# A change to a kernel

A Trainium2 kernel in Tile. Each change is traced through the code before it is run; then its result is given, and at the end why.

## The inputs

From the reference program:

~~~python
D_MODEL = 1024
BATCH = 1
SEQ = 256
DEPTH = 1
GRID_W = 64
CTX_LEN = 256
MLA_HEADS = 8
MLA_NOPE = 64
MLA_ROPE = 32
MLA_QK = MLA_NOPE + MLA_ROPE
MLA_V = 64
Q_LORA = 384
KV_LORA = 256
NA_HEADS = 8
NA_DIM = 64
NA_WIN_H = 8
NA_WIN_W = 16
MIX_WIDTH = MLA_HEADS * MLA_V + NA_HEADS * NA_DIM
Q_COLS = Q_LORA + NA_HEADS * NA_DIM
KV_COLS = KV_LORA + MLA_ROPE + 2 * NA_HEADS * NA_DIM
N_GROUPS = 4
EXPERTS_PER_GROUP = 4
N_EXPERTS = N_GROUPS * EXPERTS_PER_GROUP
TOP_K_IN_GROUP = 2
D_EXPERT = 512
Q_BLOCK = 128
ROPE_THETA = 10000.0
NORM_EPS = 1e-6
MASK_VALUE = -1e30
CHUNK = 64
D_MIX = D_MODEL
HEAD_DIM = 64
N_HEADS_A = 8
N_HEADS_B = 8
D_A = N_HEADS_A * HEAD_DIM
D_B = N_HEADS_B * HEAD_DIM
SG_BLOCK = 128
D_FF = 2816
CONV_W = 3
EPS = 1e-6
D_IN = 2 * D_A + 3 * D_B + N_HEADS_B
_drawn_inputs = setup_inputs
def setup_inputs(seed=0):
    out = dict(first_inputs(seed))
    for name, value in second_inputs(seed + 1).items():
        if name != "x":
            out[name + "_2"] = value
    return out
def setup_inputs(seed=0):
    import zlib
    import numpy as np
    out = dict(_drawn_inputs(seed))
    spreads = {}
    factors = {'b_mod': 2.728,
     'norm_attn_g': 8.0,
     'norm_ffn_g': 4.956,
     'q_a_norm_g': 8.0,
     'kv_a_norm_g': 8.0,
     'na_rel_bias': 4.467,
     'b_router_group': 8.0,
     'b_router_expert': 8.0,
     'norm_mix_g_2': 3.508,
     'sg_ln_g_2': 7.938,
     'norm_ffn_g_2': 11.191,
     'b_conv_2': 22.955,
     'norm_final_g_2': 21.554,
     'sg_b_2': 3.254}
    for name, (base, spread) in spreads.items():
        noise = np.random.default_rng([zlib.crc32(name.encode()), seed]).standard_normal(out[name].shape)
        drawn = base * np.exp(spread * noise) if base else spread * noise
        out[name] = __import__('jax').numpy.asarray(drawn.astype(out[name].dtype))
    for name, factor in factors.items():
        out[name] = (out[name] * factor).astype(out[name].dtype)
    return out
~~~

## The kernel

This version passes the check below. Parts that the changes do not touch are left out, as marked.

~~~python
import math
from contextlib import ExitStack
import numpy as np
import concourse.bass as bass
import concourse.tile as tile
from concourse import mybir
F32 = mybir.dt.float32
F32R = mybir.dt.float32r
I32 = mybir.dt.int32
AF = mybir.ActivationFunctionType
OP = mybir.AluOpType
AX = mybir.AxisListType
PSUM = bass.MemoryType.PSUM
P = 128
D = 1024
KD = 8
T = 256
# ... lines 18 to 23 left out
BW = 127
class Cols:
    def __init__(self):
        self.at, self.parts, self.n = {}, [], 0
# ... lines 28 to 32 left out
        self.at[name] = (self.n, self.n + a.shape[1])
# ... lines 34 to 37 left out
def _consts():
    c = Cols()
    f = np.float32
    c.add("ident", np.eye(P, dtype=f))
# ... lines 42 to 51 left out
    c.add("win", np.where(ok, 0.0, NEG).astype(f))
# ... lines 53 to 69 left out
    g = 2048 // (k * P)
    return a.reshape(m // g, g, P, k * P).transpose(0, 2, 1, 3).reshape(m // g, P, 2048)
def _kmaj(w):
    k, n = w.shape[0] // P, w.shape[1]
    g = 2048 // n
    return w.reshape(k // g, g, P, n).transpose(0, 2, 1, 3).reshape(k // g, P, 2048)
# ... lines 76 to 81 stand in the diff
def layout(i):
    g = {k: np.asarray(v) for k, v in i.items()}
    out = {}
    out["consts"] = _consts().array()
    v = Cols()
    cc = np.stack([g["c"][0], g["c_ctx"]], axis=-1)
    v.add("cond", cc.reshape(KD, P, 2).transpose(1, 0, 2))
    v.add("b_mod", _col(g["b_mod"][0]))
    for n in ("norm_attn_g", "norm_ffn_g", "q_a_norm_g", "kv_a_norm_g", "norm_mix_g_2", "norm_ffn_g_2"):
# ... lines 91 to 110 left out
    uq = g["w_uq"][0].reshape(3, P, 768).transpose(1, 0, 2).reshape(P, 2304)
# ... lines 112 to 126 left out
    out["relb"] = np.tile(rb.reshape(1, -1), (64, 1))
# ... lines 128 to 150 left out
def build(tc, xT, cT, consts, vec, wmod, wA, relb, wE, wC, sgw, sgb, sgln, gfin, out, dbg=None):
# ... lines 152 to 154 left out
    mm = nc.tensor.matmul
    dbg = dbg or {}
    def dump(name, ap):
        if name in dbg:
            nc.sync.dma_start(dbg[name], ap)
    with ExitStack() as top:
        def pool(st, name, bufs=1, side="left", **kw):
            return st.enter_context(tc.tile_pool(name=name, bufs=bufs, side=side, reuse_waits="tile", **kw))
        cp = pool(top, "cp")
        wp = pool(top, "wp", bufs=WPB)
# ... lines 165 to 170 stand in the diff
        C = cp.tile([P, consts.shape[1]], F32, name="C")
        nc.gpsimd.dma_start(V, vec)
        nc.gpsimd.dma_start(C, consts)
        ones = cp.tile([P, P], F32, name="ones")
        nc.vector.memset(ones, 1.0)
        eps = cp.tile([P, 1], F32, name="eps")
        nc.vector.memset(eps, EPS)
        def vv(name):
            a, b = vat[name]
            return V[:, a:b]
        def cst(name, rows=P):
            a, b = cat[name]
            return C[:rows, a:b]
        ident = cst("ident")
        cnt = [0]
        def nm_(base):
            cnt[0] += 1
            return f"{base}{cnt[0]}"
        def bank():
            return psp.tile([P, 512], F32, name=nm_("b"), tag="b")
# ... lines 191 to 193 left out
        def queue(d):
            if last[0] is not None:
                tc.add_manual_dep(d.ins, last[0].ins.name, order_only, reason="loads in order")
            last[0] = d
            return d
        def load(src, n=2048, pl=None):
            t = (pl or rawp).tile([P, 2048], F32, name=nm_("raw"), tag="raw")
            queue(nc.sync.dma_start(t[:, :n], src[:, :n]))
            return t
        splitpools = [wp]
        turn = [0]
        def split(src, n=2048, pl=None):
            raw = load(src, n, pl)
            out = []
            for a in range(0, n, 1024):
                b = min(a + 1024, n)
                pl = splitpools[turn[0] % len(splitpools)]
                turn[0] += 1
                h = pl.tile([P, 1024], F32R, name=nm_("wh"), tag="wh")
                l = pl.tile([P, 1024], F32R, name=nm_("wl"), tag="wl")
                nc.scalar.copy(h[:, : b - a], raw[:, a:b])
                nc.vector.tensor_sub(l[:, : b - a], raw[:, a:b], h[:, : b - a])
                out.append((h, l))
            return out
        def pairhl(name):
            return (ho.tile([P, KD, T], F32R, name=name + "H", tag="tH"), ho.tile([P, KD, T], F32R, name=name + "L", tag="tL"))
        def mm3(ps, a, b, start, stop):
            (ah, al), (bh, bl) = a, b
            mm(ps, ah, bh, start=start, stop=False)
            mm(ps, ah, bl, start=False, stop=False)
            mm(ps, al, bh, start=False, stop=stop)
# ... lines 225 to 227 left out
        def square_sum(acc_, m, src, pl, tag):
            if m == 0:
                nc.scalar.activation(acc_, src, AF.Square)
            else:
                sq = pl.tile([P, acc_.shape[-1]], F32, name=nm_("sq"), tag=tag)
                nc.scalar.activation(sq, src, AF.Square)
                nc.vector.tensor_add(acc_, acc_, sq)
        def rstd_cols(sums, n, col):
            nb = sums.shape[-1] // P
            pc = bank()
            for b in range(nb):
                mm(pc[:, b:b + 1], sums[:, b * P:(b + 1) * P], ones[:, 0:1], start=True, stop=True)
            nc.scalar.activation(col, pc[:, :nb], AF.Sqrt, bias=eps, scale=1.0 / n)
            nc.vector.reciprocal(col, col)
        def spread(col):
            nb = col.shape[-1]
            pb = bank()
            for b in range(nb):
                mm(pb[:, b * P:(b + 1) * P], col[:, b:b + 1].to_broadcast([P, P]), ident, start=True, stop=True)
            return pb
        sr = ExitStack()
        with ExitStack() as sa:
            ap = pool(sa, "ap")
            big = pool(sr, "big", bufs=BIG, side="right")
            def bigt(shape, name, dt=F32):
                n = int(np.prod(shape[1:]))
                t = big.tile([P, 2048], dt, name=name, tag="raw")
                t = t[:shape[0], :n]
                if len(shape) == 3:
                    return t.rearrange("p (a b) -> p a b", a=shape[1])
                if len(shape) == 4:
                    return t.rearrange("p (a b c) -> p a b c", a=shape[1], b=shape[2])
                return t
            mod = ap.tile([P, 16, 2], F32, name="mod")
            mod2 = cp.tile([P, 32], F32, name="mod2")
# ... lines 263 to 271 stand in the diff
                    nc.tensor.transpose(pt[:, i * P:(i + 1) * P], rows[:, i * P:(i + 1) * P], ident)
                src = pt.rearrange("p (i j w) -> p j i w", i=4, w=32)[:, :, :, 0:r]
                nc.vector.tensor_copy(dst.rearrange("p (j i) r -> p j i r", i=4), src)
            def mod_step(i):
                raw = load(wmod[8 + i])
                sc = sil[:, i % 8, 0:1]
                if i % 8 == 0:
# ... lines 279 to 296 stand in the diff
                CX = load(cT.rearrange("p k t -> p (k t)")).rearrange("p (k t) -> p k t", k=KD)
                sums = pp.tile([P, 512], F32, name="sumsA")
                for k in range(KD):
                    square_sum(sums[:, :T], k, X[:, k], pr, "sq")
                    square_sum(sums[:, T:], k, CX[:, k], pr, "sq")
                col = pp.tile([P, 4], F32, name="colA")
                rstd_cols(sums, D, col)
                pb = spread(col)
                xn = [bigt([P, 4, 512], f"xn{i}") for i in range(2)]
                for k in range(KD):
                    d = xn[k // 4][:, k % 4]
                    nc.vector.tensor_mul(d[:, :T], X[:, k], pb[:, :T])
                    nc.vector.tensor_mul(d[:, T:], CX[:, k], pb[:, T:])
                pm = bank()
                for k in range(KD):
                    raw = load(wmod[k])
                    for j in range(4):
                        mm(pm[32 * j:32 * j + 2], sil[:, k, :], raw[:, j * 512:(j + 1) * 512], start=k == 0, stop=k == KD - 1)
                rows = ap.tile([P, 512], F32, name="rows", tag="rows")
                nc.vector.memset(rows, 0.0)
                for j in range(4):
                    nc.vector.tensor_copy(rows[32 * j:32 * j + 2], pm[32 * j:32 * j + 2])
                modcols(rows, mod, 2)
                nc.vector.tensor_add(mod, mod, vv("b_mod")[:, 0:16].unsqueeze(2).to_broadcast([P, 16, 2]))
                G = pp.tile([P, KD, 2], F32, name="G")
                nc.vector.scalar_tensor_tensor(G, mod[:, 8:16], 1.0, vv("norm_attn_g").unsqueeze(2).to_broadcast([P, KD, 2]),
                                               op0=OP.add, op1=OP.mult)
                hHt = [bigt([P, 4, 512], f"hH{i}", F32R) for i in range(2)]
                hLt = [bigt([P, 4, 512], f"hL{i}", F32R) for i in range(2)]
                hH = [hHt[k // 4][:, k % 4] for k in range(KD)]
                hL = [hLt[k // 4][:, k % 4] for k in range(KD)]
                for k in range(KD):
                    d = xn[k // 4][:, k % 4]
                    nc.vector.tensor_scalar(d[:, :T], d[:, :T], G[:, k, 0:1], mod[:, k, 0:1], op0=OP.mult, op1=OP.add)
                    nc.gpsimd.tensor_scalar(d[:, T:], d[:, T:], G[:, k, 1:2], mod[:, k, 1:2], op0=OP.mult, op1=OP.add)
                    nc.scalar.copy(hH[k], d)
                    nc.vector.tensor_sub(hL[k], d, hH[k])
                def proj(hl, o, n, width=P):
                    ps = bank()
                    h, l = hl
                    for k in range(KD):
# ... lines 338 to 369 stand in the diff
                nc.vector.tensor_mul(kr[0:32, 0:T], ps[0:32, 0:T], rt[0:32])
                nc.vector.tensor_mul(t1, ps[32:64, 0:T], rt[32:64])
                nc.vector.tensor_add(kr[0:32, 0:T], kr[0:32, 0:T], t1)
                nc.vector.tensor_copy(kr[0:32, T:], ps[0:32, T:])
                for h in range(8):
                    nc.gpsimd.tensor_copy(KM[h // 4][64:96, h % 4], kr[0:32])
                nc.gpsimd.memset(NQ, 0.0)
                pv = [bank() for _ in range(4)]
                for c in range(4):
# ... lines 379 to 384 stand in the diff
                        s = slice(kk * 512, (kk + 1) * 512)
                        for b in range(4):
                            tb = slice(b * P, (b + 1) * P)
                            mm3(pv[b], (hH[k][:, tb], hL[k][:, tb]), (h[:, s], l[:, s]), k == 0, k == KD - 1)
                for b in range(4):
                    nc.scalar.copy(NV[:, b], pv[b])
                for c in range(2):
                    for j, hl in enumerate(split(wA[5 + c])):
                        ps = proj(hl, 0, T)
                        for hh in range(2):
                            rw = slice(64 * hh, 64 * hh + 64)
                            nc.scalar.activation(NQ[rw, 2 * c + j, hh], ps[rw, :T], AF.Copy, scale=0.125)
                    mod_step(2 + 2 * c)
                    for j, hl in enumerate(split(wA[3 + c])):
                        ps = proj(hl, 0, 512)
                        nc.scalar.copy(NK[:, 2 * c + j], ps)
                    mod_step(3 + 2 * c)
            ar = pool(sa, "ar", bufs=2)
# ... lines 403 to 454 stand in the diff
                    mm3(ps, (h, l), (kvH[:, k], kvL[:, k]), k == 0, k == 1)
# ... lines 456 to 503 stand in the diff
            ready = []
            def moe_next():
                i = moe_q[0]
                moe_q[0] += 1
                if i % (NBIG + RAW) >= NBIG:
                    return load(moe_chunk(i))
                t = big.tile([P, 2048], F32, name=nm_("raw"), tag="raw")
                d = queue(nc.sync.dma_start(t, moe_chunk(i)))
                n = i - (NBIG + RAW)
# ... lines 513 to 544 stand in the diff
            col = bp.tile([P, 2], F32, name="colB")
            rstd_cols(sums, D, col)
            rstd = spread(col)
            G2 = bp.tile([P, KD], F32, name="G2")
            nc.vector.scalar_tensor_tensor(G2, mod2[:, 16:24], 1.0, vv("norm_ffn_g"), op0=OP.add, op1=OP.mult)
            H2 = bigt([P, KD, T], "H2")
            lg = bank()
            wr = vv("w_router").rearrange("p (k n) -> p k n", n=20)
            for k in range(KD):
                nc.vector.scalar_tensor_tensor(H2[:, k], X[:, k], G2[:, k:k + 1], rstd[:, :T], op0=OP.mult, op1=OP.mult)
                nc.scalar.activation(H2[:, k], H2[:, k], AF.Identity, bias=mod2[:, 8 + k:9 + k])
                mm(lg[:20, :T], wr[:, k], H2[:, k], start=k == 0, stop=k == KD - 1)
            lgs = bp.tile([20, T], F32, name="lgs")
            nc.vector.tensor_scalar(lgs, lg[:20, :T], vv("b_router")[0:20], None, op0=OP.add)
            lt = bank()
            for b in range(2):
                nc.tensor.transpose(lt[:, b * 20:(b + 1) * 20], lgs[:, b * P:(b + 1) * P], ident[:20, :20])
            L3 = bp.tile([P, 2, 20], F32, name="L3")
            nc.vector.tensor_copy(L3, lt[:, :40].rearrange("p (b n) -> p b n", b=2))
            hTH, hTL = [w.rearrange("p k t -> p (k t)").rearrange("p (b d) -> p b d", b=2) for w in pairhl("hT")]
            for b in range(2):
                for g in range(2):
                    tk = bank()
                    for k in range(4):
                        nc.tensor.transpose(tk[:, k * P:(k + 1) * P], H2[:, 4 * g + k, b * P:(b + 1) * P], ident)
                    o = slice(g * 512, (g + 1) * 512)
                    nc.scalar.copy(hTH[:, b, o], tk)
# ... lines 572 to 574 left out
            def bc(ap_, n):
                return ap_.unsqueeze(len(ap_.shape)).to_broadcast(list(ap_.shape) + [n])
            prio = cst("prio").unsqueeze(1).to_broadcast([P, 2, 4])
# ... lines 578 to 604 left out
            m2 = small([2], "m2")
# ... lines 606 to 619 left out
            nc.vector.tensor_mul(comb, gb, pe.unsqueeze(2).to_broadcast([P, 2, 4, 4]))
            nc.vector.tensor_mul(sel, gb, oh.unsqueeze(2).to_broadcast([P, 2, 4, 4]))
# ... lines 622 to 624 left out
            mm(rk[:, 0:16], cst("before"), sel[:, 0], start=True, stop=True)
            mm(rk[:, 16:32], ones, sel[:, 0], start=True, stop=False)
            mm(rk[:, 16:32], cst("before"), sel[:, 1], start=False, stop=True)
            mm(rk[:, 32:48], ones, sel[:, 0], start=True, stop=False)
            mm(rk[:, 32:48], ones, sel[:, 1], start=False, stop=True)
# ... lines 630 to 632 left out
            nc.vector.tensor_reduce(most, rk[:, 32:48], axis=AX.X, op=OP.max)
# ... lines 634 to 636 left out
            nc.vector.scalar_tensor_tensor(place, sel, -1000.0, rank, op0=OP.mult, op1=OP.add)
            S = bigt([P, 2, NE * CAP], "S", F32R).rearrange("p b (e s) -> p b e s", s=CAP)
            slot = cst("slot")
            for q in range(4):
                for b in range(2):
                    nc.vector.tensor_tensor(S[:, b, 4 * q:4 * q + 4], bc(place[:, b, 4 * q:4 * q + 4], CAP),
                                            slot.unsqueeze(1).to_broadcast([P, 4, CAP]), op=OP.is_equal)
            dump("comb", comb)
            dump("S", S.bitcast(F32))
            over = small([2, 16], "over")
            nc.vector.tensor_scalar(over, rank, float(CAP), None, op0=OP.is_ge)
            nc.vector.tensor_mul(over, over, comb)
            ovT = bp.tile([16, T], F32, name="ovT")
            ot = bank()
            for b in range(2):
                nc.tensor.transpose(ot[:16, b * P:(b + 1) * P], over[:, b], ident)
# ... lines 653 to 658 stand in the diff
                    r.append(ready.pop(0) if ready else moe_next())
                return r
            xe = None
            for p in range(8):
                if p % 2 == 0:
                    xe = bigt([P, KD, T], f"xe{p}")
                    for k in range(KD):
# ... lines 666 to 668 left out
                        for b in range(2):
                            rhs = S[:, b, 2 * p:2 * p + 4].rearrange("p e s -> p (e s)")
                            mm(o, hTH[:, b, k * P:(k + 1) * P], rhs, start=b == 0, stop=False)
                            mm(o, hTL[:, b, k * P:(k + 1) * P], rhs, start=False, stop=b == 1)
                        if k % 2 == 1:
                            nc.scalar.copy(xe[:, k - 1:k + 1], ps.rearrange("p (k t) -> p k t", k=2))
                o0 = (p % 2) * P
                aux = bank()
                for b in range(2):
                    Sp = S[:, b, 2 * p:2 * p + 2].rearrange("p e s -> p (e s)").bitcast(F32)
                    nc.tensor.transpose(aux[:, b * P:(b + 1) * P], Sp, ident)
                for b in range(2):
                    Sp = S[:, b, 2 * p:2 * p + 2].rearrange("p e s -> p (e s)").bitcast(F32)
                    mm(aux[:, 256:272], Sp, comb[:, b], start=b == 0, stop=b == 1)
                ST = br.tile([P, T], F32R, name=f"ST{p}", tag="ST")
                nc.vector.tensor_copy(ST, aux[:, :T])
# ... lines 685 to 687 left out
                def pairmm(ps, c0):
                    for hf in range(2):
                        wa, wb = next_pair()
                        for kk in range(4):
                            k = 4 * hf + kk
                            s = slice(kk * 512, (kk + 1) * 512)
                            la = mm(ps[0:64], xe[:, k, o0:o0 + 64], wa[:, s], start=k == 0, stop=k == KD - 1)
                            lb = mm(ps[64:128], xe[:, k, o0 + 64:o0 + 128], wb[:, s], start=k == 0, stop=k == KD - 1)
                        used.extend((la, lb))
                pg = bank()
# ... lines 698 to 703 stand in the diff
                pt = bank()
                for f in range(4):
                    nc.tensor.transpose(pt[:, f * P:(f + 1) * P], sg[:, f * P:(f + 1) * P], ident)
                hd = br.tile([P, 4, P], F32, name=f"hd{p}", tag="hd")
                nc.scalar.copy(hd, pt.rearrange("p (f t) -> p f t", f=4))
                pd = [bank(), bank()]
                for hf in range(2):
                    wa, wb = next_pair()
                    for ff in range(2):
                        f = 2 * hf + ff
                        for n in range(2):
                            s = slice(ff * D + n * 512, ff * D + (n + 1) * 512)
                            la = mm(pd[n][0:64], hd[:, f, 0:64], wa[:, s], start=f == 0, stop=f == 3)
                            lb = mm(pd[n][64:128], hd[:, f, 64:128], wb[:, s], start=f == 0, stop=f == 3)
                    used.extend((la, lb))
                yH = wp.tile([P, D], F32R, name=f"yH{p}", tag="wh")
                yL = wp.tile([P, D], F32R, name=f"yL{p}", tag="wl")
                for n in range(2):
# ... lines 722 to 737 stand in the diff
            with tc.If(n_most > CAP):
                with tc.For_i(0, NE, 1) as e:
                    cr = br.tile([P, T], F32, name="cr", tag="cr", bufs=1)
                    nc.gpsimd.dma_start(cr, ovD[bass.ds(e, 1)].to_broadcast([P, T]))
                    def dload(c):
                        t = rawp.tile([P, 2048], F32, name=f"fw{c}", tag="raw")
                        nc.sync.dma_start(t, wE[bass.ds(e, 1), c].rearrange("o p n -> p (o n)"))
                        return t
                    hid = br.tile([P, 4, T], F32, name="hid", tag="hid", bufs=1)
                    wg = [dload(0), dload(1)]
                    for f in range(4):
                        pg = bank()
                        for k in range(KD):
                            s = slice((k % 4) * 512 + f * P, (k % 4) * 512 + (f + 1) * P)
                            mm(pg[:, :T], wg[k // 4][:, s], H2[:, k], start=k == 0, stop=k == KD - 1)
                        nc.scalar.activation(hid[:, f], pg[:, :T], AF.Silu)
                    wu = [dload(2), dload(3)]
                    for f in range(4):
                        pu = bank()
                        for k in range(KD):
                            s = slice((k % 4) * 512 + f * P, (k % 4) * 512 + (f + 1) * P)
                            mm(pu[:, :T], wu[k // 4][:, s], H2[:, k], start=k == 0, stop=k == KD - 1)
# ... lines 760 to 762 left out
                    for m in range(KD):
                        ps = bank()
                        for f in range(4):
                            s = slice((f % 2) * D + m * P, (f % 2) * D + (m + 1) * P)
                            mm(ps[:, :T], wd[f // 2][:, s], hid[:, f], start=f == 0, stop=f == 3)
                        nc.vector.scalar_tensor_tensor(X[:, m], ps[:, :T], mod2[:, 24 + m:25 + m], X[:, m], op0=OP.mult, op1=OP.add)
        dump("x2", X)
        last[0] = None
        sr.close()
        with ExitStack() as sc:
# ... lines 773 to 807 left out
            def tokproj(c0):
                pw = [bank(), bank()]
                for c in range(2):
                    ch = csplit(c0 + c)
                    for kk in range(4):
# ... lines 813 to 815 left out
                        for b in range(2):
                            tb = slice(b * P, (b + 1) * P)
# ... lines 818 to 836 left out
            pqs = [proj2(hl) for hl in pre]
# ... lines 838 to 876 left out
            pt = bank()
# ... lines 878 to 918 left out
            def gate_tok():
                pw = tokproj(8)
                for b in range(2):
                    nc.scalar.activation(va[:, b * 8:(b + 1) * 8].rearrange("p g d -> p (g d)"), pw[b], AF.Gelu,
                                         scale=rzc[:, b:b + 1])
# ... lines 924 to 936 left out
            for j in range(4):
                rs = cr.tile([P, 4], F32, name=nm_("rs"), tag="rs", bufs=3)
                nm = cr.tile([P, 4], F32, name=nm_("nm"), tag="nm", bufs=3)
# ... lines 940 to 954 left out
                pts = []
                for hh in range(2):
                    pT = bank()
                    for i in range(3):
                        b, kb = (0, 0) if i == 0 else (1, i - 1)
                        nc.tensor.transpose(pT[:, i * P:(i + 1) * P], prs[b][:, hh, kb * P:(kb + 1) * P], ident)
                    pS = cr.tile([P, 384], F32, name=nm_("pSc"), tag="pS", bufs=4)
                    nc.scalar.copy(pS, pT[:, :384])
                    pts.append(pS)
                po = bank()
                for i in range(3):
                    for hh in range(2):
# ... lines 967 to 969 left out
                        kb = 1 if i == 2 else 0
# ... lines 971 to 1011 left out
            for k in range(KD):
                hf = cr.tile([P, T], F32, name=f"hfd{k}", tag="hf")
# ... lines 1014 to 1042 left out
            def ff_down(i, m):
# ... lines 1044 to 1046 left out
                for b in range(2):
                    tb = slice(b * P, (b + 1) * P)
# ... lines 1049 to 1088 left out
~~~

## The check

Each version is built for the chip and then run in the instruction-level simulator with its race detector on. The run must end, and the outputs must be finite and agree with the reference within bounds. A version can fail by a data race, a semaphore race, a deadlock, NaN or inf, wrong values, a read of memory that it has not written, or a refusal by the build. The simulator fills memory that was never written with NaN and refuses most reads of bytes that still belong to an earlier tile. Tile gives a tile its slot at its first write; tiles of one tag take their slots in the order in which the code first writes them, while other ready work may be reordered; a deadlock over slots is found when the kernel is built.

## Change 1, to the kernel above

~~~diff
--- before.py
+++ after.py
@@ -76,6 +76,8 @@
 def _pad(a):
     return np.concatenate([a, np.zeros((P, 2048 - a.shape[1]), a.dtype)], axis=1)[None]
 VEC_AT = {}
+LEAD = 2
+MANUAL = {mybir.EngineType.PE}
 WPB = 2
 RAW = 4
 BIG = 12
@@ -165,6 +167,7 @@
         ho = pool(top, "ho")
         rawp = pool(top, "rawp", bufs=RAW, side="right")
         psp = top.enter_context(tc.tile_pool(name="psp", bufs=8, space=PSUM))
+        top.enter_context(tc.manual_schedule(engines=MANUAL))
         X = cp.tile([P, KD, T], F32, name="X")
         nc.sync.dma_start(X, xT)
         V = cp.tile([P, vec.shape[1]], F32, name="V")
@@ -263,9 +266,6 @@
             sil = ap.tile([P, KD, 2], F32, name="sil")
             nc.scalar.activation(sil, vv("cond").rearrange("p (k r) -> p k r", r=2), AF.Silu)
             acc = ap.tile([P, 2048], F32, name="acc")
-            kvHL = pairhl("kv")
-            kvH, kvL = [w.rearrange("p k t -> p (k t)")[:, :1024].rearrange("p (m n) -> p m n", m=2) for w in kvHL]
-            qH, qL = [w.rearrange("p k t -> p (k t)")[:, 1024:1792].rearrange("p (m n) -> p m n", m=3) for w in kvHL]
             def modcols(rows, dst, r):
                 pt = bank()
                 for i in range(4):
@@ -279,18 +279,19 @@
                     nc.vector.tensor_scalar(acc, raw, sc, None, op0=OP.mult)
                 else:
                     nc.vector.scalar_tensor_tensor(acc, raw, sc, acc, op0=OP.mult, op1=OP.add)
-                if i % 8 == 7:
-                    hf = i // 8
-                    pm = bank()
-                    for j in range(4):
-                        mm(pm[32 * j:32 * j + 1], ones[:, 0:1], acc[:, j * 512:(j + 1) * 512], start=True, stop=True)
-                    rows = ap.tile([P, 512], F32, name=f"rows{hf}", tag="rows")
-                    nc.gpsimd.memset(rows, 0.0)
-                    for j in range(4):
-                        nc.vector.tensor_copy(rows[32 * j:32 * j + 1], pm[32 * j:32 * j + 1])
-                    m2 = mod2[:, hf * 16:(hf + 1) * 16]
-                    modcols(rows, m2.unsqueeze(2), 1)
-                    nc.vector.tensor_add(m2, m2, vv("b_mod")[:, 16 + hf * 16:32 + hf * 16])
+            def mod_end(hf):
+                pm = bank()
+                for j in range(4):
+                    mm(pm[32 * j:32 * j + 1], ones[:, 0:1], acc[:, j * 512:(j + 1) * 512], start=True, stop=True)
+                rows = ap.tile([P, 512], F32, name=f"rows{hf}", tag="rows")
+                nc.gpsimd.memset(rows, 0.0)
+                for j in range(4):
+                    nc.vector.tensor_copy(rows[32 * j:32 * j + 1], pm[32 * j:32 * j + 1])
+                return rows
+            def mod_cols(hf, rows):
+                m2 = mod2[:, hf * 16:(hf + 1) * 16]
+                modcols(rows, m2.unsqueeze(2), 1)
+                nc.vector.tensor_add(m2, m2, vv("b_mod")[:, 16 + hf * 16:32 + hf * 16])
             with ExitStack() as sp:
                 pp = pool(sp, "pp")
                 pr = pool(sp, "pr", bufs=2)
@@ -338,32 +339,48 @@
                         s = slice(o + k * width, o + (k + 1) * width)
                         mm3(ps[:width, :n], (h[:, s], l[:, s]), (hH[k][:, :n], hL[k][:, :n]), k == 0, k == KD - 1)
                     return ps
-                def latent(chunks, n, g, dim, tag, H, L):
-                    m = len(chunks)
-                    lat = pp.tile([P, m, n], F32, name=f"lat{tag}")
-                    sl = pp.tile([P, n], F32, name=f"sl{tag}")
-                    for i, hl in enumerate(chunks):
-                        ps = proj(hl, 0, n)
-                        nc.scalar.copy(lat[:, i], ps[:, :n])
-                        square_sum(sl, i, ps[:, :n], pr, "sql")
-                    c = pp.tile([P, n // P], F32, name=f"col{tag}")
-                    rstd_cols(sl, dim, c)
-                    r = spread(c)
-                    for i in range(m):
-                        nc.vector.scalar_tensor_tensor(lat[:, i], lat[:, i], g[:, i:i + 1], r[:, :n], op0=OP.mult, op1=OP.mult)
-                        nc.scalar.copy(H[:, i], lat[:, i])
-                        nc.vector.tensor_sub(L[:, i], lat[:, i], H[:, i])
+                class Latent:
+                    def __init__(self, m, n, g, dim, tag, H, L):
+                        self.m, self.n, self.g, self.dim, self.tag, self.H, self.L = m, n, g, dim, tag, H, L
+                        self.lat = pp.tile([P, m, n], F32, name=f"lat{tag}")
+                        self.sl = pp.tile([P, n], F32, name=f"sl{tag}")
+                    def part(self, i, hl):
+                        ps = proj(hl, 0, self.n)
+                        nc.scalar.copy(self.lat[:, i], ps[:, :self.n])
+                        square_sum(self.sl, i, ps[:, :self.n], pr, "sql")
+                    def stats(self):
+                        self.c = pp.tile([P, self.n // P], F32, name=f"col{self.tag}")
+                        rstd_cols(self.sl, self.dim, self.c)
+                    def finish(self):
+                        r = spread(self.c)
+                        lat, H, L = self.lat, self.H, self.L
+                        for i in range(self.m):
+                            nc.vector.scalar_tensor_tensor(lat[:, i], lat[:, i], self.g[:, i:i + 1], r[:, :self.n], op0=OP.mult, op1=OP.mult)
+                            nc.scalar.copy(H[:, i], lat[:, i])
+                            nc.vector.tensor_sub(L[:, i], lat[:, i], H[:, i])
                 QM = bigt([96, 8, T], "QM")
                 KM = [bigt([96, 4, 512], f"KM{i}") for i in range(2)]
                 VM = bigt([P, 4, 512], "VM")
                 NQ = bigt([P, 4, 2, T], "NQ")
                 NK = bigt([P, 4, 512], "NK")
                 NV = bigt([P, 4, 512], "NV")
-                latent(split(wA[0]), 512, vv("kv_a_norm_g"), 256, "kv", kvH, kvL)
-                ch = split(wA[1])
-                ch2 = split(wA[2], 1536)
-                latent(ch + ch2[:1], T, vv("q_a_norm_g"), 384, "q", qH, qL)
-                ps = proj(ch2[1], 0, 512, 64)
+                kv_ = bigt([P, 4, 512], "kvHL", F32R)
+                kvH, kvL = kv_[:, 0:2], kv_[:, 2:4]
+                q_ = bigt([P, 6, T], "qHL", F32R)
+                qH, qL = q_[:, 0:3], q_[:, 3:6]
+                kvl = Latent(2, 512, vv("kv_a_norm_g"), 256, "kv", kvH, kvL)
+                ql = Latent(3, T, vv("q_a_norm_g"), 384, "q", qH, qL)
+                for i, hl in enumerate(split(wA[0])):
+                    kvl.part(i, hl)
+                for i, hl in enumerate(split(wA[1])):
+                    ql.part(i, hl)
+                    if i == 0:
+                        kvl.stats()
+                kvl.finish()
+                ch = split(wA[2], 1536)
+                ql.part(2, ch[0])
+                ps = proj(ch[1], 0, 512, 64)
+                ql.stats()
                 kr = pp.tile([64, 512], F32, name="kr")
                 t1 = pp.tile([32, T], F32, name="t1")
                 rt = cst("ropeT")
@@ -379,6 +396,8 @@
                     if c % 2 == 0:
                         ch = split(wA[7 + c // 2])
                         mod_step(c // 2)
+                    if c == 1:
+                        ql.finish()
                     h, l = ch[c % 2]
                     for kk in range(2):
                         k = 2 * c + kk
@@ -403,52 +422,72 @@
             oH, oL = pairhl("o")
             win = cst("win")
             def softmax(ps, n):
-                nm = ar.tile([P, 1], F32, name=nm_("nm"), tag="nm", bufs=4)
+                nm = ar.tile([P, 1], F32, name=nm_("nm"), tag="nm", bufs=3)
                 nc.vector.tensor_reduce(nm, ps, axis=AX.X, op=OP.max, negate=True)
-                rs = ar.tile([P, 1], F32, name=nm_("rs"), tag="rs", bufs=4)
+                rs = ar.tile([P, 1], F32, name=nm_("rs"), tag="rs", bufs=3)
                 pt = ar.tile([P, 512], F32, name=nm_("P"), tag="P", bufs=3)
                 nc.scalar.activation(pt[:, :n], ps, AF.Exp, bias=nm, accum_out=rs)
                 nc.vector.reciprocal(rs, rs)
                 nc.vector.tensor_scalar(pt[:, :n], pt[:, :n], rs, None, op0=OP.mult)
                 return pt
-            def attn_pair(pair, na):
+            class Unit:
+                def __init__(self, pair, na, b, hh, group):
+                    self.pair, self.na, self.b, self.hh, self.group = pair, na, b, hh, group
+                def scores(self):
+                    pair, b, hh = self.pair, self.b, self.hh
+                    h = 2 * pair + hh
+                    tb = slice(b * P, (b + 1) * P)
+                    ps = bank()
+                    if self.na:
+                        bt = ar.tile([P, 4, 64], F32, name=nm_("bt"), tag="bt", bufs=4)
+                        for r in range(2):
+                            src = bass.AP(relb.tensor, offset=(h * 7 + 3 - 2 * b - r) * BW + 63, ap=[[56 * BW - 1, 64], [BW, 4], [1, 64]])
+                            nc.gpsimd.dma_start(bt[64 * r:64 * r + 64], src)
+                        nc.gpsimd.tensor_add(bt, bt, win.unsqueeze(1).to_broadcast([P, 4, 64]))
+                        mm(ps, NQ[:, pair, hh, tb], NK[:, pair], start=True, stop=True)
+                        nc.vector.tensor_add(ps[:, :T], ps[:, :T], bt.rearrange("p r c -> p (r c)"))
+                    else:
+                        mm(ps, QM[:, h, tb], KM[h // 4][:, h % 4], start=True, stop=True)
+                    self.p = softmax(ps, 512)
+                def turn(self):
+                    pt = bank()
+                    for kb in range(4):
+                        nc.tensor.transpose(pt[:, kb * P:(kb + 1) * P], self.p[:, kb * P:(kb + 1) * P], ident)
+                    self.pS = ar.tile([P, 512], F32, name=nm_("pS"), tag="pS", bufs=4)
+                    nc.scalar.copy(self.pS, pt)
+            def values(ua, ub):
+                pair, b, na = ua.pair, ua.b, ua.na
+                tb = slice(b * P, (b + 1) * P)
                 Vt = NV if na else VM
                 po = bank()
-                for b in range(2):
-                    tb = slice(b * P, (b + 1) * P)
-                    pts = []
-                    for hh in range(2):
-                        h = 2 * pair + hh
-                        ps = bank()
-                        if na:
-                            bt = ar.tile([P, 4, 64], F32, name=nm_("bt"), tag="bt", bufs=4)
-                            for r in range(2):
-                                src = bass.AP(relb.tensor, offset=(h * 7 + 3 - 2 * b - r) * BW + 63, ap=[[56 * BW - 1, 64], [BW, 4], [1, 64]])
-                                nc.gpsimd.dma_start(bt[64 * r:64 * r + 64], src)
-                            nc.gpsimd.tensor_add(bt, bt, win.unsqueeze(1).to_broadcast([P, 4, 64]))
-                            mm(ps, NQ[:, pair, hh, tb], NK[:, pair], start=True, stop=True)
-                            nc.vector.tensor_add(ps[:, :T], ps[:, :T], bt.rearrange("p r c -> p (r c)"))
-                        else:
-                            mm(ps, QM[:, h, tb], KM[h // 4][:, h % 4], start=True, stop=True)
-                        pr_ = softmax(ps, 512)
-                        pt = bank()
-                        for kb in range(4):
-                            nc.tensor.transpose(pt[:, kb * P:(kb + 1) * P], pr_[:, kb * P:(kb + 1) * P], ident)
-                        pS = ar.tile([P, 512], F32, name=nm_("pS"), tag="pS", bufs=4)
-                        nc.scalar.copy(pS, pt)
-                        pts.append(pS)
-                    for kb in range(4):
-                        for hh in range(2):
-                            h = 2 * pair + hh
-                            mm(po[64 * hh:64 * hh + 64, tb], Vt[:, kb, h * 64:(h + 1) * 64], pts[hh][:, kb * P:(kb + 1) * P], start=kb == 0, stop=kb == 3)
+                for kb in range(4):
+                    for u in (ua, ub):
+                        h = 2 * pair + u.hh
+                        mm(po[64 * u.hh:64 * u.hh + 64, :P], Vt[:, kb, h * 64:(h + 1) * 64], u.pS[:, kb * P:(kb + 1) * P], start=kb == 0, stop=kb == 3)
                 c = pair + (4 if na else 0)
-                nc.scalar.copy(oH[:, c], po[:, :T])
-                nc.vector.tensor_sub(oL[:, c], po[:, :T], oH[:, c])
-            for pair in range(4):
-                attn_pair(pair, True)
-                mod_step(6 + pair)
-            ukv = split(wA[9])
-            for j in range(4):
+                nc.scalar.copy(oH[:, c, tb], po[:, :P])
+                nc.vector.tensor_sub(oL[:, c, tb], po[:, :P], oH[:, c, tb])
+            def attend(na, fills, every=None):
+                us = [Unit(pair, na, b, hh, None) for pair in range(4) for b in range(2) for hh in range(2)]
+                fills = list(fills)
+                n = len(us)
+                done = 0
+                for i in range(LEAD):
+                    us[i].scores()
+                for i, u in enumerate(us):
+                    if i + LEAD < n:
+                        us[i + LEAD].scores()
+                    want = -(-len(fills) * (i + 1) // n)
+                    while done < want:
+                        fills[done]()
+                        done += 1
+                    u.turn()
+                    if i % 2 == 0 and i:
+                        values(us[i - 2], us[i - 1])
+                    if every:
+                        every(i)
+                values(us[n - 2], us[n - 1])
+            def ukv_k(j):
                 ps = bank()
                 for k in range(2):
                     h, l = [w[:, j * P:(j + 1) * P] for w in ukv[k]]
@@ -456,48 +495,74 @@
                 for hh in range(2):
                     hd = 2 * j + hh
                     nc.scalar.copy(KM[hd // 4][0:64, hd % 4], ps[64 * hh:64 * hh + 64])
-            for b in range(4):
+            def ukv_v(b):
                 ps = bank()
                 tb = slice(b * P, (b + 1) * P)
                 for k in range(2):
                     h, l = [w[:, 512:1024] for w in ukv[k]]
                     mm3(ps, (kvH[:, k, tb], kvL[:, k, tb]), (h, l), k == 0, k == 1)
                 nc.scalar.copy(VM[:, b], ps)
-            uq = split(wA[10], 1536) + split(wA[11], 768)
-            pqs = [[bank(), bank()] for _ in range(2)]
-            for (h, l), lo in zip(uq, (0, 1024, 1536)):
-                hi = lo + (512 if lo == 1024 else 1024 if lo == 0 else 768)
+            pqs = {}
+            def uq_part(i):
+                if i == 0:
+                    uqs.extend(split(wA[10], 1536))
+                    for b in range(2):
+                        for g in range(2):
+                            pqs[b, g] = bank()
+                if i == 2:
+                    uqs.extend(split(wA[11], 768))
+                (h, l), lo, hi = uqs[i], (0, 1024, 1536)[i], (1024, 1536, 2304)[i]
                 for k in range(3):
                     for g in range(2):
-                        x, y = max(lo, k * 768 + g * 384), min(hi, k * 768 + (g + 1) * 384)
+                        d = k * 768 + g * 384
+                        x, y = max(lo, d), min(hi, d + 384)
                         if x < y:
-                            d = k * 768 + g * 384
                             for b in range(2):
                                 tb = slice(b * P, (b + 1) * P)
-                                mm3(pqs[b][g][:, x - d:y - d], (qH[:, k, tb], qL[:, k, tb]), (h[:, x - lo:y - lo], l[:, x - lo:y - lo]),
+                                mm3(pqs[b, g][:, x - d:y - d], (qH[:, k, tb], qL[:, k, tb]), (h[:, x - lo:y - lo], l[:, x - lo:y - lo]),
                                     k == 0, k == 2)
             cs = cst("cos").rearrange("p (b f) -> p b f", b=2)
             sn = cst("sin").rearrange("p (b f) -> p b f", b=2)
-            for b in range(2):
-                tb = slice(b * P, (b + 1) * P)
+            qts = {}
+            def uq_rope(b, g):
                 cb = cs[:, b:b + 1].to_broadcast([P, 4, 16])
                 sb_ = sn[:, b:b + 1].to_broadcast([P, 4, 16])
-                for g in range(2):
-                    pq = pqs[b][g]
-                    qt = ar.tile([P, 4, 96], F32, name=nm_("qt"), tag="qt", bufs=1)
-                    src = pq[:, 0:384].rearrange("p (h c) -> p h c", c=96)
-                    nc.scalar.copy(qt[:, :, 0:64], src[:, :, 0:64])
-                    x1, x2 = src[:, :, 64:80], src[:, :, 80:96]
-                    for lo, ca, cb_, op in ((64, cb, sb_, OP.subtract), (80, sb_, cb, OP.add)):
-                        ta = ar.tile([P, 4, 16], F32, name=nm_("ta"), tag="ta")
-                        tb_ = ar.tile([P, 4, 16], F32, name=nm_("tb"), tag="tb")
-                        nc.vector.tensor_mul(ta, x1, ca)
-                        nc.vector.tensor_mul(tb_, x2, cb_)
-                        nc.vector.tensor_tensor(qt[:, :, lo:lo + 16], ta, tb_, op=op)
-                    pt = bank()
-                    for j in range(4):
-                        nc.tensor.transpose(pt[:96, j * P:(j + 1) * P], qt[:, j], ident)
-                    gate = nc.scalar.activation(QM[:, 4 * g:4 * g + 4, tb], pt[:96].rearrange("p (j t) -> p j t", j=4), AF.Copy, scale=96 ** -0.5)
+                qt = ar.tile([P, 4, 96], F32, name=nm_("qt"), tag="qt", bufs=2)
+                src = pqs[b, g][:, 0:384].rearrange("p (h c) -> p h c", c=96)
+                nc.scalar.copy(qt[:, :, 0:64], src[:, :, 0:64])
+                x1, x2 = src[:, :, 64:80], src[:, :, 80:96]
+                for lo, ca, cb_, op in ((64, cb, sb_, OP.subtract), (80, sb_, cb, OP.add)):
+                    ta = ar.tile([P, 4, 16], F32, name=nm_("ta"), tag="ta", bufs=1)
+                    tb_ = ar.tile([P, 4, 16], F32, name=nm_("tb"), tag="tb", bufs=1)
+                    nc.vector.tensor_mul(ta, x1, ca)
+                    nc.vector.tensor_mul(tb_, x2, cb_)
+                    nc.vector.tensor_tensor(qt[:, :, lo:lo + 16], ta, tb_, op=op)
+                qts[b, g] = qt
+            gates = []
+            def uq_turn(b, g):
+                pt = bank()
+                for j in range(4):
+                    nc.tensor.transpose(pt[:96, j * P:(j + 1) * P], qts[b, g][:, j], ident)
+                gates.append(nc.scalar.activation(QM[:, 4 * g:4 * g + 4, b * P:(b + 1) * P], pt[:96].rearrange("p (j t) -> p j t", j=4), AF.Copy,
+                                                  scale=96 ** -0.5))
+            uqs = []
+            ukv = split(wA[9])
+            F = lambda f, *a: (lambda: f(*a))
+            order = [(0, 0), (0, 1), (1, 0), (1, 1)]
+            fills = [F(ukv_k, j) for j in range(4)] + [F(ukv_v, b) for b in range(4)] + [F(uq_part, i) for i in range(3)]
+            fills += [F(lambda: [uq_rope(*x) for x in order[:2]])]
+            fills += [F(lambda: [uq_turn(*order[0]), uq_rope(*order[2])]), F(lambda: [uq_turn(*order[1]), uq_rope(*order[3])])]
+            fills += [F(uq_turn, *order[2]), F(uq_turn, *order[3])]
+            rows_ = []
+            def na_every(i):
+                if i % 4 == 3:
+                    mod_step(6 + i // 4)
+                if i == 9:
+                    rows_.append(mod_end(0))
+                if i == 11:
+                    mod_cols(0, rows_[0])
+            attend(True, fills, na_every)
+            gate = gates[-1]
             NBIG = BIG - 4
             moe_q = [0]
             used = []
@@ -513,32 +578,27 @@
                 tc.add_manual_dep(d.ins, (used[n] if n >= 0 else gate).ins.name, complete, reason="prefetch")
                 return t
             ready.extend(moe_next() for _ in range(NBIG))
-            for pair in range(4):
-                attn_pair(pair, False)
-                mod_step(10 + pair)
-            mod_step(14)
+            ws = {}
+            def w_out_tile(c0, ks, m, then=None):
+                if m % 4 == 0:
+                    ws[c0] = split(wA[c0 + m // 4])
+                h, l = ws[c0][(m % 4) // 2]
+                ps = bank()
+                for i, k in enumerate(ks):
+                    s = slice((m % 2) * 512 + i * P, (m % 2) * 512 + (i + 1) * P)
+                    mm3(ps[:, :T], (h[:, s], l[:, s]), (oH[:, k], oL[:, k]), i == 0, i == 3)
+                nc.vector.scalar_tensor_tensor(X[:, m], ps[:, :T], mod2[:, m:m + 1], X[:, m], op0=OP.mult, op1=OP.add)
+            attend(False, [F(w_out_tile, 12, range(4, 8), m) for m in range(8)], lambda i: mod_step(10 + i // 3) if i % 3 == 2 and i < 15 else None)
             mod_step(15)
+            rows_.append(mod_end(1))
+            mod_cols(1, rows_[1])
             dump("oH", oH.bitcast(F32))
-            dump("mod2", mod2)
-            def w_out_half(c0, ks):
-                for c in range(2):
-                    sp_ = split(wA[c0 + c])
-                    for j in range(4):
-                        m = 4 * c + j
-                        h, l = sp_[j // 2]
-                        ps = bank()
-                        for i, k in enumerate(ks):
-                            s = slice((j % 2) * 512 + i * P, (j % 2) * 512 + (i + 1) * P)
-                            mm3(ps[:, :T], (h[:, s], l[:, s]), (oH[:, k], oL[:, k]), i == 0, i == 3)
-                        nc.vector.scalar_tensor_tensor(X[:, m], ps[:, :T], mod2[:, m:m + 1], X[:, m], op0=OP.mult, op1=OP.add)
-                        yield m
-            for m in w_out_half(12, range(4, 8)):
-                pass
         sb = ExitStack()
         bp = pool(sb, "bp")
         br = pool(sb, "br", bufs=2)
         sums = bp.tile([P, T], F32, name="sums")
-        for m in w_out_half(14, range(0, 4)):
+        for m in range(8):
+            w_out_tile(14, range(0, 4), m)
             square_sum(sums, m, X[:, m], br, "sqs")
         dump("x1", X)
         with sb:
@@ -653,6 +713,18 @@
             nc.vector.tensor_copy(ovT, ot[:16, :T])
             ovD = tc.dram_tile([16, T], F32, name="ovD")
             nc.gpsimd.dma_start(ovD, ovT)
+            pend = None
+            def combine(yH, yL, ST):
+                for m in range(KD):
+                    if m % 2 == 0:
+                        ps = bank()
+                    o = ps[:, (m % 2) * T:(m % 2 + 1) * T]
+                    mm(o, yH[:, m * P:(m + 1) * P], ST, start=True, stop=False)
+                    mm(o, yL[:, m * P:(m + 1) * P], ST, start=False, stop=True)
+                    if m % 2 == 1:
+                        for mi in (m - 1, m):
+                            nc.vector.scalar_tensor_tensor(X[:, mi], ps[:, (mi % 2) * T:(mi % 2 + 1) * T], mod2[:, 24 + mi:25 + mi], X[:, mi],
+                                                           op0=OP.mult, op1=OP.add)
             def next_pair():
                 r = []
                 for _ in range(2):
@@ -698,6 +770,8 @@
                 pairmm(pg, 0)
                 pu = bank()
                 pairmm(pu, 2)
+                if pend:
+                    combine(*pend)
                 sg = br.tile([P, 512], F32, name=f"sg{p}", tag="sg")
                 nc.scalar.activation(sg, pg, AF.Silu)
                 nc.vector.scalar_tensor_tensor(sg, sg, wt, pu, op0=OP.mult, op1=OP.mult)
@@ -722,16 +796,8 @@
                     o = slice(n * 512, (n + 1) * 512)
                     nc.scalar.copy(yH[:, o], pd[n])
                     nc.vector.tensor_sub(yL[:, o], pd[n], yH[:, o])
-                for m in range(KD):
-                    if m % 2 == 0:
-                        ps = bank()
-                    o = ps[:, (m % 2) * T:(m % 2 + 1) * T]
-                    mm(o, yH[:, m * P:(m + 1) * P], ST, start=True, stop=False)
-                    mm(o, yL[:, m * P:(m + 1) * P], ST, start=False, stop=True)
-                    if m % 2 == 1:
-                        for mi in (m - 1, m):
-                            nc.vector.scalar_tensor_tensor(X[:, mi], ps[:, (mi % 2) * T:(mi % 2 + 1) * T], mod2[:, 24 + mi:25 + mi], X[:, mi],
-                                                           op0=OP.mult, op1=OP.add)
+                pend = (yH, yL, ST)
+            combine(*pend)
             pre = split(wC[0])
             last[0] = None
             n_most = nc.values_load(mosti[0:1, 0:1], min_val=0, max_val=T)
~~~

### Trace

1. Hunks in order.
- Globals: `LEAD = 2`, `MANUAL` holding PE; `tc.manual_schedule(engines=MANUAL)` entered on `top`, so PE keeps written order.
- `kvHL = pairhl("kv")` goes; kvH/kvL and qH/qL move from `ho` into `big` tiles `kv_` and `q_`.
- `mod_step` loses its tail, which becomes `mod_end` (one bank, `rows`) and `mod_cols`.
- `latent` becomes class `Latent` with part, stats and finish; `ql.finish()` moves to c == 1 of the NV loop.
- `ar`: nm/rs bufs 4 to 3, qt 1 to 2, ta/tb 2 to 1.
- `attn_pair` becomes `Unit`, `values`, `attend`; `po` is one bank per (pair, b), columns 0:128.
- ukv/uq work becomes 16 fills; `w_out_half` becomes `w_out_tile`.
- MoE `combine` is deferred by one p through `pend`.

2. Does `big` (12 slots, one tag) overflow with two more tiles? First writes in order: xn 2, hH/hL 4, kv_ (`kvl.finish`), KM 2 (rows 64:96), NQ (memset), q_ (c == 1), NV, NK, VM, QM. xn has its last reader in `nc.vector.tensor_sub(hL[k], d, hH[k])`, before kv_. Up to NV the total is 12 even with xn counted, and NK takes an xn slot, leaving 4+1+2+1+1+1+1 = 11 live. The last hH/hL reader is the NK projection, so VM (fill 4) and QM (fill 12) bring the live count to at most 7+2 = 9. After `attend(True)`, kv_, q_, NQ, NK and NV have had all their readers; KM 2, VM and QM remain, and `NBIG = BIG - 4` = 8 prefetches fill exactly 12. H2, S and the first xe then use slots of KM, VM and QM after `attend(False)`.

3. Are the new views complete and legal? `bigt([P, 4, 512], ..., F32R)` uses 2048 words; `kv_[:, 0:2]` gives two rows of 512, as `Latent(2, 512, ...)` expects. q_ uses 6*256 = 1536 words, and H and L get three rows each. `finish` writes every row with `nc.scalar.copy(H[:, i]...)` and `tensor_sub(L[:, i]...)`, reading SBUF. kv_ is first read by fill 0, q_ by fill 8; both finishes come earlier. The removed `pairhl("kv")` leaves no reader of the old names.

4. Latent order: `sl` is written by `square_sum` with m == 0, then added. For kv both parts run before `kvl.stats()`, called after `ql.part(0)`; `self.c` exists before `kvl.finish()`. For q, parts 0 and 1 come from wA[1] and part 2 from `ch[0]` of wA[2]; stats follow, and finish comes inside the NV loop. Live banks there: four pv plus one spread bank, 5 of 8. `pp` is still open.

5. Does PE in written order starve on banks? In `attend(True)`, n = 16 and the fills number 4+4+3+1+2+2 = 16, so `want` = i+1, one per trip. Before the loop: scores 0 and 1. Trip 0: scores 2, `ukv_k(0)`, turn 0. Trip 8: scores 10, `uq_part(0)` takes four pqs banks, turn 8, values(6, 7). Trips 8 to 13 keep at most those four; a score bank is read by reduce and Exp, a turn bank by `scalar.copy`, a po bank by copy and sub, none needing a later PE instruction. `mod_end(0)` at trip 9 and `mod_cols` at trip 11 are equally short. Every first write waits only on earlier code.

6. Small tags in `ar`. P has bufs 3: at trip i, `scores(i+2)` needs P of i-1 freed, and `turn(i-1)` is earlier. pS has 4: at even i, i-2, i-1 and i are live, three, before `values(us[i - 2], us[i - 1])`. qt has 2: trip 11 writes (0,0) and (0,1); trip 12 does `uq_turn(*order[0])` before `uq_rope(*order[2])`; trip 13 repeats it. ta and tb with one slot are consumed by `tensor_tensor` before the next pair. nm and rs at three end with `softmax`.

7. The uq column arithmetic. Part 0, lo 0 hi 1024: k=0 writes 0:384 of both g with start, then k=1, g=0 writes columns 0:256. Part 1, 1024 to 1536: k=1, g=0 columns 256:384, and g=1 all 384. Part 2: k=2 with stop. Could the start flag wipe a partial sum? The PSUM page of the Trainium skill says a first matmul clears the bits of its whole bank in the quadrants written; only k=0 carries start, with one group per bank, so nothing open is cleared. `uq_rope` starts at trip 11, after part 2 at trip 10.

8. Value matmuls: `po[64 * u.hh:64 * u.hh + 64, :P]`, kb outer, two halves. Each half begins with start at kb == 0 inside the other's open group. The halves occupy quadrants 0-1 and 2-3, so by the same page they are independent. The Units list runs pair, b, hh, so us[i-2] and us[i-1] share pair and b. Trip 14 handles (12, 13) and the tail (14, 15); each c, tb of oH/oL gets written once. Reads stay inside `po[:, :P]`.

9. Modulation. Steps: 0 and 1 in the NV loop, 2 to 5 in NQ/NK, 6 to 9 at trips 3, 7, 11, 15, then 10 to 14 at i = 2, 5, 8, 11, 14, and 15 after. Could step 8 overwrite `acc` early? `mod_end(0)` at trip 9 reads acc after step 7 (trip 7); step 8 comes at trip 11, a tracked overwrite. `mod_cols(0)` precedes every `w_out_tile`, which needs mod2 columns 0:8. `mod_end(1)` follows step 15 and precedes G2. `rows` has one slot, its earlier transposes being earlier in code.

10. Weight slots wh/wl, two each. ukv holds both until fill 7; `split(wA[10], 1536)` at fill 8 takes both; wA[11] at fill 10 needs the slot of `uqs[0]`, whose last use is fill 8. `w_out_tile` splits at m % 4 == 0, its predecessors' users all earlier. Sync loads are chained in code order; the prefetches wait on `gates[-1]`, the trip-15 activation, and loads behind them feed only later work. No cycle closes.

11. Projection out: `attend(False, ...)` fills use k = 4..7, the NA half, finished by then; wA[14] and wA[15] use k = 0..3 after `attend(False)`. The `i` index gives s within 1024. `w_out_tile` after `sa` closes touches only wp, rawp, oH, X and mod2, all in `top` pools.

12. Deferred combine. ST has two buffers in `br`: ST of p+1 is written before `combine(p)`, two live; ST of p+2 comes after it. yH/yL of p+1 are written after `combine(p)`. Banks: pg, pu and the rotating combine banks. `combine(*pend)` after p = 7 precedes `pre = split(wC[0])` and the `tc.If` that updates X. No output is dropped or added twice.

13. Space: `ar` gains 1536 bytes from qt and loses 512 from ta/tb plus the nm/rs buffers, about 1 KiB net. The printed tiles around it reach roughly 205 kB before C and V, whose full widths stand in left-out lines, so a total cannot be formed.

14. Also unseen: much of the second block, which now runs with PE in written order, and the builder's handling of `manual_schedule` around `tc.If`. The printed parts there show no first write that depends on later code.

15. Weighing: no fault closed. The riskiest new access is the use of `big` slots by kv_ and q_ while hH/hL live, closed by the early last read of xn in `tensor_sub(hL[k], d, hH[k])` and by VM and QM being written only after the NK projections. Remaining risks, ranked, are a slot deadlock in the unseen second block and the unsummed space. The forecast is that the version would pass.

Verdict before the run: it passes the check (chance of passing: 80 in 100).

### Result

The version passed the check.

## Why change 1 passed

A near version deadlocked:

~~~text
DeadlockException: Deadlock detected!
Tile rows1_2120 (needed by I-2121, InstMemset from kernel.py::290) is waiting for a slot of tag 'rows' of pool 'ap' (bufs=1); all of that tag's slots are held by rows0_1354.
Tile oH_937 (needed by I-1076, InstTensorCopy from kernel.py::467) is waiting for a slot of tag 'tH' of pool 'ho' (bufs=1); all of that tag's slots are held by kvH_93.
Tile bt258_1516 (needed by I-1517, InstDMACopy from kernel.py::444) is waiting for a slot of tag 'bt' of pool 'ar' (bufs=4); all of that tag's slots are held by bt206_1317, bt214_1361, bt225_1411, bt244_1466.
[cut]
~~~

From that version to this one:

~~~diff
--- before.py
+++ after.py
@@ -267,7 +267,4 @@
             nc.scalar.activation(sil, vv("cond").rearrange("p (k r) -> p k r", r=2), AF.Silu)
             acc = ap.tile([P, 2048], F32, name="acc")
-            kvHL = pairhl("kv")
-            kvH, kvL = [w.rearrange("p k t -> p (k t)")[:, :1024].rearrange("p (m n) -> p m n", m=2) for w in kvHL]
-            qH, qL = [w.rearrange("p k t -> p (k t)")[:, 1024:1792].rearrange("p (m n) -> p m n", m=3) for w in kvHL]
             def modcols(rows, dst, r):
                 pt = bank()
@@ -368,4 +365,8 @@
                 NK = bigt([P, 4, 512], "NK")
                 NV = bigt([P, 4, 512], "NV")
+                kv_ = bigt([P, 4, 512], "kvHL", F32R)
+                kvH, kvL = kv_[:, 0:2], kv_[:, 2:4]
+                q_ = bigt([P, 6, T], "qHL", F32R)
+                qH, qL = q_[:, 0:3], q_[:, 3:6]
                 kvl = Latent(2, 512, vv("kv_a_norm_g"), 256, "kv", kvH, kvL)
                 ql = Latent(3, T, vv("q_a_norm_g"), 384, "q", qH, qL)
~~~

The likeliest break was the first write of `oH`: `nc.scalar.copy(oH[:, c, tb], po[:, :P])`, first reached at trip 2 of `attend(True, ...)`. `oH` shares tag `tH` with the H tile of any other `pairhl` call, and that tag has one slot. Here `kv_ = bigt(...)` and `q_ = bigt(...)` put the latents in `big`, so `tH` is free.

In the near version `kvHL = pairhl("kv")` held it, and the q views lived in the same tile, so its last reader was `uq_part(2)` at trip 10. The message says so: `oH_937` waits on `kvH_93`. With PE in written order, undrained `po` banks from trips 2, 4, 6 and 8 plus four `pqs` banks likely fill all eight before trip 9's scores. The message does not print the bank line. `rows0` then likely stays held because its transposes come at trip 11, and the `bt` wait likely follows as well.

The rule, a slot passing on only after its holder's last reader, comes from the message and the code. The earlier kernel wrote `oH` under the same holder. It had one `po` per pair, four in all, which with four `pqs` banks makes eight, and no further bank was needed before the kv/q reads ended. That likely protected it.

On a chip. No chip run of this version is shown, and a pass in the simulator leaves that open.

The trace in hindsight. Step 2 decided most, counting `big` at 12 and then 11, and step 5 counted the banks. Neither checked the slot of `oH`. Step 5's "Every first write waits only on earlier code" is true here, but was asserted without naming tag `tH`; step 3 noted the removed `pairhl("kv")` only for its readers. Step 11 is false: "touches only wp, rawp, oH, X and mod2" omits the PSUM bank from `psp` and `oL`, harmless since both belong to outer pools. Steps 13 and 14 rested on left-out lines; the pass settles the space total and the ordering in the second block for this build. Step 8's "Each half begins with start at kb == 0 inside the other's open group" is true only of the second half: the first half's start is issued before the other group opens. The independence by quadrant stands. The recounted trips, fills, columns and modulation steps hold.

To carry over. When a kernel fixes PE to written order and interleaves producers with consumers, check for each single-slot tag that the holder's last reader comes before the next tile's first write, or that the PSUM banks held meanwhile leave room to reach that reader.
